# A change to a kernel

A Trainium2 kernel in Tile. Each change is traced through the code before it is run; then its result is given, and at the end why.

## The inputs

From the reference program:

~~~python
D_MODEL = 1024
BATCH = 1
SEQ = 512
DEPTH = 1
N_META = 16
POOL_WIDTH = D_MODEL // 2
POOL_WINDOWS = (2, 4, 8, 16)
POOL_GROUP = POOL_WIDTH // len(POOL_WINDOWS)
N_HEADS = 8
HEAD_DIM = 64
ATTN_WIDTH = N_HEADS * HEAD_DIM
Q_BLOCK = 128
RMS_EPS = 1e-6
IN_SIZES = (POOL_WIDTH, POOL_WIDTH, ATTN_WIDTH, ATTN_WIDTH, ATTN_WIDTH, ATTN_WIDTH, N_HEADS, D_MODEL, D_MODEL)
N_IN = 2 * POOL_WIDTH + 4 * ATTN_WIDTH + N_HEADS + 2 * D_MODEL
N_HEADS_2 = D_MODEL // HEAD_DIM
N_SB_HEADS = N_HEADS_2 // 2
N_CA_HEADS = N_HEADS_2 - N_SB_HEADS
D_SB = N_SB_HEADS * HEAD_DIM
D_CA = N_CA_HEADS * HEAD_DIM
D_IN = 3 * D_SB + 3 * D_CA
D_FF = 4 * D_MODEL
CHUNK = 64
LEFT_CHUNKS = 8
BAND = (LEFT_CHUNKS + 1) * CHUNK
REL_CLIP = 128
N_REL = 2 * REL_CLIP + 1
EPS = 1e-6
NEG_INF = -1e30
_drawn_inputs = setup_inputs
def setup_inputs(seed=0):
    out = dict(first_inputs(seed))
    for name, value in second_inputs(seed + 1).items():
        if name != "x":
            out[name + "_2"] = value
    return out
def setup_inputs(seed=0):
    import zlib
    import numpy as np
    out = dict(_drawn_inputs(seed))
    spreads = {}
    factors = {'meta_tokens': 3.465,
     'norm_g': 6.23,
     'final_norm_g': 2.872,
     'g_norm1_2': 8.0,
     'g_q_2': 8.0,
     'g_k_2': 8.0,
     'rel_bias_2': 8.0,
     'g_norm2_2': 8.0,
     'b_ada_2': 3.408}
    for name, (base, spread) in spreads.items():
        noise = np.random.default_rng([zlib.crc32(name.encode()), seed]).standard_normal(out[name].shape)
        drawn = base * np.exp(spread * noise) if base else spread * noise
        out[name] = __import__('jax').numpy.asarray(drawn.astype(out[name].dtype))
    for name, factor in factors.items():
        out[name] = (out[name] * factor).astype(out[name].dtype)
    return out
~~~

## The kernel

This version passes the check below. Parts that the changes do not touch are left out, as marked.

~~~python
from contextlib import ExitStack
import concourse.bass as bass
import concourse.tile as tile
from concourse import mybir
from concourse._compat import with_exitstack
from concourse.masks import make_identity
F32 = mybir.dt.float32
F32R = mybir.dt.float32r
AF = mybir.ActivationFunctionType
OP = mybir.AluOpType
AX = mybir.AxisListType
PSUM = bass.MemoryType.PSUM
D = 1024
S = 512
NM = 16
NP = S + NM
KT = D // 128
FF = 4 * D
NEG = -1e30
EPS = 1e-6
IN_N = 5128
C_U, C_ZP, C_Q, C_K, C_V, C_ZA, C_F, C_GP, C_GA = 0, 512, 1024, 1536, 2048, 2560, 3072, 3080, 4104
SHARE1 = 0.5
SHARE2 = 0.9
LAG_SB = 2
LAT_SM = 2600.0
LAT_SB = 4000.0
LAT_PV = 1000.0
def f(ap):
    return ap.bitcast(F32)
@with_exitstack
def hybrid_then_adaln_block(ctx, tc, a, out, tap=None):
    nc = tc.nc
    pe, act, dve, pool, sp = nc.tensor, nc.scalar, nc.vector, nc.gpsimd, nc.sync
    consts = ctx.enter_context(tc.tile_pool(name="consts", bufs=1))
    wts = ctx.enter_context(tc.tile_pool(name="wts", bufs=1))
    resid = ctx.enter_context(tc.tile_pool(name="resid", bufs=1))
    hpool = ctx.enter_context(tc.tile_pool(name="hpool", bufs=1))
    small = ctx.enter_context(tc.tile_pool(name="small", bufs=1))
    pbank = ctx.enter_context(tc.tile_pool(name="pbank", bufs=1, space=PSUM))
    def bank():
        return pbank.tile([128, 512], F32, name="ps", tag="ps", bufs=8)
    ctx.enter_context(tc.manual_schedule(engines={mybir.EngineType.PE}))
    done = {}
    clk = [0.0]
    def mark(name, late=2200.0):
        done[name] = clk[0] + late
    def at(t):
        return ("@", t)
    def ripe_at(need):
        if need is None:
            return 0.0
        return need[1] if need[0] == "@" else done.get(need, float("inf"))
    def weave(*streams):
        share, streams = [x[0] for x in streams], [x[1] for x in streams]
        n = len(streams)
        spent, need, live = [0.0] * n, [None] * n, [True] * n
        while any(live):
            up = [q for q in range(n) if live[q]]
            ready = [q for q in up if ripe_at(need[q]) <= clk[0]]
            if not ready:
                clk[0] = min(ripe_at(need[q]) for q in up)
                assert clk[0] < float("inf"), need
                continue
            q = min(ready, key=lambda q: spent[q] / share[q])
            need[q] = None
            try:
                got = next(streams[q])
            except StopIteration:
                live[q] = False
                continue
            if isinstance(got, tuple):
                need[q] = got
            else:
                spent[q] += got
                clk[0] += got
    def run(gen):
        weave((1.0, gen))
    def sm(shape, name, bufs=4):
        return small.tile(shape, F32, name=name, tag=name, bufs=bufs)
    def rows(x, r0, n, width, c0, ncols, step=None):
        step = width if step is None else step
        return bass.AP(tensor=x.tensor, offset=x.offset + r0 * width + c0, ap=[[step, n], [1, ncols]])
    def wcols(x, width, c0, ncols, kt=KT, r0=0):
        return bass.AP(tensor=x.tensor, offset=x.offset + r0 * width + c0,
                       ap=[[width, 128], [128 * width, kt], [1, ncols]])
    def bcast(x, off, n, parts=128):
        return bass.AP(tensor=x.tensor, offset=x.offset + off, ap=[[0, parts], [1, n]])
    lo_turn = [0]
    def lo_of(dst, raw, hi, eng=None):
        (eng or pool).tensor_tensor(dst, raw, f(hi), op=OP.subtract)
    def split(dst_hi, dst_lo, raw, eng=None):
        act.copy(dst_hi, raw)
        lo_of(dst_lo, raw, dst_hi, eng)
    def weights(aps, shape, hi=None, lo=None):
        raw = wts.tile([128] + shape, F32, name="wr", tag="wr", bufs=4)
        if len(aps) == 1:
            sp.dma_start(raw, aps[0])
        else:
            n = shape[0] // len(aps)
            for i, x in enumerate(aps):
                sp.dma_start(raw[:, i * n:(i + 1) * n, :], x)
        if hi is None:
            hi = wts.tile([128] + shape, F32R, name="wh", tag="wh", bufs=3)
            lo = wts.tile([128] + shape, F32R, name="wl", tag="wl", bufs=3)
        lo_turn[0] += 1
        split(hi, lo, raw, dve if lo_turn[0] % 4 == 0 else pool)
        return hi, lo
    def mm3(ps, lh, ll, rh, rl, start, stop):
        pe.matmul(ps, lh, rh, start=start, stop=False)
        pe.matmul(ps, lh, rl, start=False, stop=False)
        pe.matmul(ps, ll, rh, start=False, stop=stop)
    def rstd(r, ss, n):
        parts = ss.shape[0]
        ms, y, t = (sm([128, 1], x)[:parts] for x in ("rs_m", "rs_y", "rs_t"))
        dve.tensor_scalar(ms, ss, -0.5 / n, -0.5 * EPS, op0=OP.mult, op1=OP.add)
        act.activation(y, ss, AF.Ln, scale=1.0 / n, bias=eps_c[:parts])
        act.activation(y, y, AF.Exp, scale=-0.5)
        dve.tensor_scalar(t, y, y, ms, op0=OP.mult, op1=OP.mult)
        dve.scalar_tensor_tensor(r, t, 1.5, y, op0=OP.add, op1=OP.mult)
        return r
    act.preload_act_table_set("natural_log_exp_and_others")
    eps_c = consts.tile([128, 1], F32, name="eps_c")
    pool.memset(eps_c, EPS)
    ident = consts.tile([128, 128], F32, name="ident")
    make_identity(nc, ident)
    ones_f = consts.tile([128, 128], F32, name="ones_f")
    pool.memset(ones_f, 1.0)
    nones = consts.tile([128, 128], F32R, name="nones")
    dve.tensor_scalar(nones, ones_f, -1.0, None, op0=OP.mult)
    sel = consts.tile([104, 8], F32R, name="sel")
    dve.memset(f(sel), 0.0)
    for q in (0, 32, 64, 96):
        dve.tensor_scalar(sel[q:q + 8, :], ident[q:q + 8, q:q + 8], -1.0, None, op0=OP.mult)
    NV = 78
    V_G1, V_G2, V_PS, V_BA, V_C, V_GQ, V_GK = 0, 8, 16, 20, 68, 76, 77
    vc = consts.tile([128, NV], F32, name="vc")
    mod = consts.tile([128, 48], F32, name="mod")
    scl = consts.tile([128, 4, 8], F32, name="scl")
    def load_vecs():
        vrow = wt([NV, 128], "T")
        for x, r0, n in ((a["g_norm1_2"], V_G1, 8), (a["g_norm2_2"], V_G2, 8), (a["pool_scale"], V_PS, 4),
                         (a["b_ada_2"], V_BA, 48), (a["c_2"], V_C, 8)):
            sp.dma_start(vrow[r0:r0 + n, :], rows(x, 0, n, 128, 0, 128))
        for x, r0 in ((a["g_q_2"], V_GQ), (a["g_k_2"], V_GK)):
            for q in range(2):
                sp.dma_start(vrow[r0:r0 + 1, 64 * q:64 * q + 64], rows(x, 0, 1, 64, 0, 64))
        ps = bank()
        pe.transpose(ps[:, :NV], vrow, ident[:NV, :NV])
        dve.tensor_copy(vc, ps[:, :NV])
        c = vc[:, V_C:V_C + 8]
        e = sm([128, 8], "csilu", 1)
        act.activation(e, c, AF.Exp, scale=-1.0)
        dve.tensor_scalar(e, e, 1.0, None, op0=OP.add)
        dve.reciprocal(e, e)
        dve.tensor_tensor(c, c, e, op=OP.mult)
        dve.tensor_scalar(vc[:, V_GQ:V_GQ + 1], vc[:, V_GQ:V_GQ + 1], 0.125, None, op0=OP.mult)
    ada_acc = {}
    def ada(v, k):
        raw = wts.tile([128, D], F32, name="wr", tag="wr", bufs=4)
        sp.dma_start(raw, rows(a["w_ada_2"], 128 * k, 128, 6 * D, v * D, D))
        cs = vc[:, V_C + k:V_C + k + 1]
        if k == 0:
            ada_acc[v] = consts.tile([128, D], F32, name="ada", tag="ada", bufs=1)
            dve.tensor_scalar(ada_acc[v], raw, cs, None, op0=OP.mult)
        else:
            dve.scalar_tensor_tensor(ada_acc[v], raw, cs, ada_acc[v], op0=OP.mult, op1=OP.add)
        if k < KT - 1:
            return
        acc = ada_acc[v]
        if v in (2, 5):
            gt = gtp[v]
            for n in range(2):
                ps = bank()
                pe.matmul(ps, ones_f, acc[:, 512 * n:512 * n + 512], start=True, stop=True)
                dve.tensor_tensor(gt[n], ps, gt[n], op=OP.add)
            return
        ps = bank()
        for j in range(8):
            pe.matmul(ps[:, j:j + 1], acc[:, 128 * j:128 * j + 128], ones_f[:, :1], start=True, stop=True)
        dve.tensor_tensor(mod[:, 8 * v:8 * v + 8], ps[:, :8], vc[:, V_BA + 8 * v:V_BA + 8 * v + 8], op=OP.add)
        if v in (1, 4):
            g = vc[:, V_G1:V_G1 + 8] if v == 1 else vc[:, V_G2:V_G2 + 8]
            dve.scalar_tensor_tensor(scl[:, v // 2, :], mod[:, 8 * v:8 * v + 8], 1.0, g,
                                     op0=OP.add, op1=OP.mult)
    gtp = {}
    xr = [resid.tile([128, D], F32, name="xr", tag="xr", bufs=4) for _ in range(4)]
    def sigmoid(dst, ps):
        act.activation(dst, ps, AF.Abs)
        act.activation(dst, dst, AF.Exp, scale=-1.0)
        act.activation(dst, dst, AF.Ln, bias=1.0)
        dve.scalar_tensor_tensor(dst, ps, 0.0, dst, op0=OP.min, op1=OP.subtract)
        act.activation(dst, dst, AF.Exp)
    todo = []
    def ada_step(n=1):
        for _ in range(n):
            if todo:
                ada(*todo.pop(0))
    work = ctx.enter_context(tc.tile_pool(name="work", bufs=1))
    dram = ctx.enter_context(tc.tile_pool(name="dram", bufs=1, space=bass.MemoryType.DRAM))
    BUFS = {"QK": 2, "PT": 3, "Y": 4, "V": 1, "T": 6, "Z": 2, "PTm": 2, "strip": 1, "Cm": 1, "yt": 1, "Vm": 1}
    def wt(shape, tag, dt=F32):
        return work.tile(shape, dt, name=tag, tag=tag, bufs=BUFS[tag])
    def gated(shape, tag, late, dt=F32):
        t = wt(shape, tag, dt)
        dve.tensor_copy(t[:, :1], late[:shape[0], :1])
        return t
    tri_f = wt([128, 128], "T")
    pool.affine_select(tri_f, ones_f, pattern=[[-1, 128]], base=0, channel_multiplier=1,
                       compare_op=OP.is_ge, fill=0.0)
    ntri = consts.tile([128, 128], F32R, name="ntri")
    dve.tensor_scalar(ntri, tri_f, -1.0, None, op0=OP.mult)
    strip = wt([128, NP], "strip")
    pool.memset(strip, 0.0)
    pool.affine_select(strip, strip, pattern=[[-1, NP]], base=384 + NM, channel_multiplier=1,
                       compare_op=OP.is_ge, fill=NEG)
    Cm = wt([104, NP], "Cm", F32R)
    dve.memset(f(Cm), 0.0)
    x_meta = wt([128, D], "PT")[:NM]
    sp.dma_start(x_meta, a["meta_tokens"])
    gnb = wt([128, D], "QK")
    sp.dma_start(xr[0], rows(a["x"], 0, 128, D, 0, D))
    sp.dma_start(gnb, bcast(a["norm_g"], 0, D))
    wv = {}
    wvt = {}
    def load_wv(i):
        n = 256 + 8 * i
        hi = wt([128, KT, n], "Y", F32R)
        lo = wt([128, KT, n], "Y", F32R)
        for j in range(2):
            weights([wcols(a["w_in"], IN_N, C_V + 256 * i + 128 * j, 128)], [KT, 128],
                    hi[:, :, 128 * j:128 * j + 128], lo[:, :, 128 * j:128 * j + 128])
        if i:
            raw = wt([128, KT, 8], "T")
            sp.dma_start(raw, wcols(a["w_in"], IN_N, C_F, 8))
            split(hi[:, :, 256:264], lo[:, :, 256:264], raw)
        wv[i] = (hi, lo)
    load_wv(0)
    for t in range(1, 4):
        sp.dma_start(xr[t], rows(a["x"], 128 * t, 128, D, 0, D))
        if t == 1:
            load_wv(1)
    bfb = sm([128, 8], "bfb", 1)
    sp.dma_start(bfb, bcast(a["b_forget"], 0, 8))
    hh = [hpool.tile([128, 4, NP], F32R, name="hh", tag="h", bufs=4) for _ in range(2)]
    hl = [hpool.tile([128, 4, NP], F32R, name="hl", tag="h", bufs=4) for _ in range(2)]
    def h_of(k, c0, n):
        return hh[k // 4][:, k % 4, c0:c0 + n], hl[k // 4][:, k % 4, c0:c0 + n]
    def first_norm(x, np_, c0):
        xn = wt([128, D], "PT")[:np_]
        ss = sm([128, 1], "ss")[:np_]
        act.activation(xn, x, AF.Square, accum_out=ss)
        r = rstd(sm([128, 1], "rs_r")[:np_], ss, D)
        dve.scalar_tensor_tensor(xn, x, r, gnb[:np_], op0=OP.mult, op1=OP.mult)
        for b in range(2):
            ps = bank().rearrange("p (k n) -> p k n", k=4)
            for k in range(4):
                pe.transpose(ps[:, k, :np_], xn[:, 512 * b + 128 * k:512 * b + 128 * k + 128], ident[:np_, :np_])
            act.copy(hh[b][:, :, c0:c0 + np_], ps[:, :, :np_])
            dve.tensor_tensor(hl[b][:, :, c0:c0 + np_], ps[:, :, :np_], f(hh[b][:, :, c0:c0 + np_]),
                              op=OP.subtract)
    V = wt([128, 4, 512], "V")
    Vm = wt([NM, 512], "Vm")
    fl = sm([128, 5, 8], "fl", 1)
    dve.memset(fl, 0.0)
    def v_tile(t):
        c0, np_ = (0, NM) if t == 4 else (NM + 128 * t, 128)
        dst = Vm if t == 4 else V[:, t, :]
        for i in range(2):
            ps = bank()
            wh, wl = wv[i]
            for k in range(KT):
                h, l = h_of(k, c0, np_)
                mm3(ps[:np_, :256 + 8 * i], h, l, wh[:, k, :], wl[:, k, :], k == 0, k == KT - 1)
            act.copy(dst[:, 256 * i:256 * i + 256], ps[:np_, :256])
            if i:
                dve.tensor_tensor(fl[:np_, t, :], ps[:np_, 256:264], bfb[:np_], op=OP.add)
    first_norm(xr[0], 128, NM)
    first_norm(x_meta, NM, 0)
    first_norm(xr[1], 128, NM + 128)
    v_tile(0)
    v_tile(4)
    first_norm(xr[2], 128, NM + 256)
    v_tile(1)
    first_norm(xr[3], 128, NM + 384)
    v_tile(2)
    v_tile(3)
    load_vecs()
    UT = wt([128, NP], "T")
    pool.memset(UT, 1.0)
    pool.affine_select(UT, UT, pattern=[[1, NP]], base=0, channel_multiplier=-1, compare_op=OP.is_ge, fill=0.0)
    UTr = wt([128, NP], "T", F32R)
    dve.tensor_copy(UTr, UT)
    ab = sm([128, 40], "fab", 1)
    lf = sm([128, 40], "flf", 1)
    flv = fl.rearrange("p t h -> p (t h)")
    act.activation(ab, flv, AF.Abs)
    act.activation(ab, ab, AF.Exp, scale=-1.0)
    act.activation(ab, ab, AF.Ln, bias=1.0)
    dve.scalar_tensor_tensor(lf, flv, 0.0, ab, op0=OP.min, op1=OP.subtract)
    lfh = small.tile([128, 5, 8], F32R, name="lfh")
    lfl = small.tile([128, 5, 8], F32R, name="lfl")
    act.copy(lfh.rearrange("p t h -> p (t h)"), lf)
    dve.tensor_tensor(lfl.rearrange("p t h -> p (t h)"), lf, f(lfh.rearrange("p t h -> p (t h)")), op=OP.subtract)
    cr, cm = bank(), bank()
    for i, part in enumerate((lfh, lfl)):
        pe.matmul(cm[:8, :NM], part[:NM, 4, :], UTr[:NM, :NM], start=i == 0, stop=i == 1)
        pe.matmul(cr[:8, :], part[:NM, 4, :], UTr[:NM, NM:], start=i == 0, stop=False)
    for i, part in enumerate((lfh, lfl)):
        for t in range(4):
            pe.matmul(cr[:8, 128 * t:], part[:, t, :], UTr[:, :S - 128 * t], start=False, stop=i == 1 and t == 3)
    for src, c0, n in ((cm, 0, NM), (cr, NM, S)):
        for q in (0, 64):
            act.copy(Cm[q:q + 8, c0:c0 + n], src[:8, :n])
            dve.tensor_tensor(Cm[q + 32:q + 40, c0:c0 + n], src[:8, :n], f(Cm[0:8, c0:c0 + n]), op=OP.subtract)
    if tap: tap("fl", flv); tap("V0", V[:, 3, :]); tap("hh", f(hh[0][:, 1, :])); tap("hl", f(hl[0][:, 1, :])); tap("Cm", f(Cm))
    def mtile(c0, cols, src, width, out_cb):
        wh, wl = weights([wcols(src, width, c0, 128)], [KT, 128])
        for i, (q0, n) in enumerate(cols):
            ps = bank()
            for k in range(KT):
                h, l = h_of(k, q0, n)
                mm3(ps[:, :n], wh[:, k, :], wl[:, k, :], h, l, k == 0, k == KT - 1)
                yield n / 0.8
            out_cb(i, ps)
    REAL = [(NM, 512)]
    ALL = [(0, 264), (264, 264)]
# ... lines 328 to 331 left out
    QK, SZ = {}, {}
    def w_in_tile(c0, cols, cb):
        return mtile(c0, cols, a["w_in"], IN_N, cb)
    def qk1(p):
        qk = wt([128, 2080], "QK", F32R)
        qh, ql, kh, kl = QK[p] = qk[:, 0:512], qk[:, 512:1024], qk[:, 1024:1552], qk[:, 1552:2080]
        def q_out(_, ps):
            act.activation(qh, ps, AF.Copy, scale=0.125)
            dve.scalar_tensor_tensor(ql, ps, 0.125, f(qh), op0=OP.mult, op1=OP.subtract)
        def k_out(i, ps):
            s = slice(264 * i, 264 * i + 264)
            act.copy(kh[:, s], ps[:, :264])
            dve.tensor_tensor(kl[:, s], ps[:, :264], f(kh[:, s]), op=OP.subtract)
        yield from w_in_tile(C_Q + 128 * p, REAL, q_out)
        yield from w_in_tile(C_K + 128 * p, ALL, k_out)
        mark(("qk", p))
    def za(p):
        def out_cb(_, ps):
            SZ[p] = wt([128, 512], "Z")
            sigmoid(SZ[p], ps)
            dve.tensor_tensor(SZ[p], SZ[p], ps, op=OP.mult)
        yield from w_in_tile(C_ZA + 128 * p, REAL, out_cb)
        mark(("za", p))
    def attn1():
        units = [(p, i, e) for p in range(4) for i in range(4) for e in range(2)]
        st, P = {}, {}
        def scores(p, i, e):
            qh, ql, kh, kl = QK[p]
            r, c = slice(64 * e, 64 * e + 64), slice(64 * e, 64 * e + 40)
            cs = sel[c, 2 * p + e:2 * p + e + 1].to_broadcast([40, 128])
            if i == 0:
                st[p, e] = (wt([128, 4, 512], "PT"), wt([NM, 512], "PTm"))
            L = NM + 128 * (i + 1)
            x = P[p, i, e] = wt([128, NP], "T")
            nmx, sums = sm([128, 1], "nmx"), sm([128, 1], "sums")
            t, low = 0, 3.0e38
            for c0, n in ((0, L),) if i < 3 else ((0, 264), (264, 264)):
                N = max(n, 256)
                ps = bank()
                mm3(ps[:, :N], qh[r, 128 * i:128 * i + 128], ql[r, 128 * i:128 * i + 128],
                    kh[r, c0:c0 + N], kl[r, c0:c0 + N], True, False)
                pe.matmul(ps[:, :N], cs, Cm[c, c0:c0 + N], start=False, stop=True)
                m0 = 384 - 128 * i + c0
                dve.tensor_tensor_reduce(x[:, c0:c0 + n], ps[:, :n], strip[:, m0:m0 + n], scale=-1.0,
                                         scalar=low, op0=OP.add, op1=OP.min, accum_out=nmx)
                if c0 == 0 and i == 3:
                    low, nmx = nmx, sm([128, 1], "nmx")
                t += 4 * N / 2.4
            act.activation(x[:, :L], x[:, :L], AF.Exp, scale=-1.0, bias=nmx, accum_out=sums)
            dve.reciprocal(sums, sums)
            dve.tensor_scalar(x[:, :L], x[:, :L], sums, None, op0=OP.mult)
            return t
# ... lines 384 to 413 left out
        LAG = 2
# ... lines 415 to 431 left out
    PW = []
    U = {}
    def u_tile(g):
        u = U[g] = wt([128, NP], "T")
        def out_cb(i, ps):
            act.copy(u[:, 264 * i:264 * i + 264], ps[:, :264])
# ... lines 438 to 445 left out
        pp = resid.tile([128, 2, 512], F32R, name="xp", tag="xr", bufs=4)
        U[g] = (pp[:, 0, :], pp[:, 1, :])
        split(*U[g], pf, dve)
    def zp(g):
        sz = resid.tile([128, 512], F32, name="xz", tag="xr", bufs=4)
        def out_cb(_, ps):
            sigmoid(sz, ps)
            dve.tensor_tensor(sz, sz, ps, op=OP.mult)
        yield from w_in_tile(C_ZP + 128 * g, REAL, out_cb)
        ps = bank()
        mm3(ps, PW[0][:, g, :], PW[1][:, g, :], *U[g], True, True)
        yield 650
        dve.scalar_tensor_tensor(sz, ps, vc[:, V_PS + g:V_PS + g + 1], sz, op0=OP.mult, op1=OP.mult)
        split(yph[:, g, :], ypl[:, g, :], sz, dve)
    mh, ml = [], []
    def ups(m):
        up = weights([wcols(a["w_up_pool"], D, 128 * m, 128, 4), wcols(a["w_up_attn"], D, 128 * m, 128, 4)], [8, 128])
        parts = []
        sgs = resid.tile([128, 2, 512], F32, name="xs", tag="xr", bufs=4)
        for b, (c, yh, yl) in enumerate(((C_GP, yph, ypl), (C_GA, yah, yal))):
            sg = sgs[:, b, :]
            yield from w_in_tile(c + 128 * m, REAL, lambda _, ps, sg=sg: sigmoid(sg, ps))
            parts.append(sg)
        for b, (c, yh, yl) in enumerate(((C_GP, yph, ypl), (C_GA, yah, yal))):
            if m == 0 and b:
                yield ("attn1",)
            ps = bank()
            for k in range(4):
                mm3(ps, up[0][:, 4 * b + k, :], up[1][:, 4 * b + k, :], yh[:, k, :], yl[:, k, :], k == 0, k == 3)
                yield 650
            dve.tensor_tensor(parts[b], ps, parts[b], op=OP.mult)
        if m % 4 == 0:
            mh.append(wt([128, 4, 512], "QK", F32R))
            ml.append(wt([128, 4, 512], "PT", F32R))
        mf = parts[1]
        dve.tensor_tensor(mf, parts[0], parts[1], op=OP.add)
        split(mh[m // 4][:, m % 4, :], ml[m // 4][:, m % 4, :], mf, dve)
    def dense1():
        for p in range(4):
            yield from za(p)
            ada_step()
            if p < 3:
                yield from qk1(p + 1)
                ada_step(2)
        raw = wts.tile([128, 4, 128], F32, name="wr", tag="wr", bufs=4)
        sp.dma_start(raw, bass.AP(tensor=a["pool_w"].tensor, offset=a["pool_w"].offset,
                                  ap=[[128, 128], [128 * 128, 4], [1, 128]]))
        pw = resid.tile([128, 2, 4, 128], F32R, name="pw", tag="xr", bufs=4)
        PW[:] = [pw[:, 0], pw[:, 1]]
        split(*PW, raw, dve)
        yield from u_tile(0)
        ada_step()
        for g in range(4):
            if g < 3:
                yield from u_tile(g + 1)
                ada_step()
            yield from zp(g)
            ada_step()
        for m in range(8):
            yield from ups(m)
            ada_step(2)
    todo += [(v, k) for v in (0, 1, 3, 4) for k in range(8)]
    run(qk1(0))
    weave((SHARE1, attn1()), (1.0, dense1()))
    ada_step(32)
    def col_norm(tts, t, hh_, hl_, gcol, bcol):
        for b in range(4):
            ps = bank().rearrange("p (k n) -> p k n", k=2)
            t32 = tmp([128, 2, 256])
            for q in range(2):
                k = 2 * b + q
                for i, tt in enumerate(tts):
                    pe.transpose(ps[:, q, 128 * i:128 * i + 128], t[i][k // 4][:, 128 * (k % 4):128 * (k % 4) + 128], ident)
                if q:
                    act.activation(t32[:, q, :], ps[:, q, :], AF.Identity, scale=gcol[:, k:k + 1], bias=bcol[:, k:k + 1])
                else:
                    dve.tensor_scalar(t32[:, q, :], ps[:, q, :], gcol[:, k:k + 1], bcol[:, k:k + 1], op0=OP.mult, op1=OP.add)
            o = (slice(None), slice((2 * b) % 4, (2 * b) % 4 + 2), slice(128 * tts[0], 128 * tts[0] + 256))
            act.copy(hh_[b // 2][o], t32)
            dve.tensor_tensor(hl_[b // 2][o], t32, f(hh_[b // 2][o]), op=OP.subtract)
    CACHED = (4, 5, 6, 7)
    def rows_mm(pss, tts, w, k, ml_of, start, stop):
        for i, tt in enumerate(tts):
            c = slice(128 * tt, 128 * tt + 128)
            h, l = ml_of(k)
            for n in range(2):
                s = slice(512 * n, 512 * n + 512)
                mm3(pss[i][n], h[:, c], l[:, c], w[0][:, s], w[1][:, s], start, stop)
    def rows_weights(w, k, kept=None, tags=None):
        hi = lo = None
        if k in CACHED and kept is not None:
            q = (k - 4) // 2
            if k % 2 == 0:
                kept[q] = (wt([128, 2, D], tags[2 * q], F32R), wt([128, 2, D], tags[2 * q + 1], F32R))
            hi, lo = kept[q][0][:, k % 2, :], kept[q][1][:, k % 2, :]
        return weights([rows(w, 128 * k, 128, D, 0, D)], [D], hi, lo)
    def rows_second(tts, w, of, kept, middle):
        pss = [[bank(), bank()] for _ in tts]
        order = CACHED + (0, 1, 2, 3)
        for n, k in enumerate(order):
            q = (k - 4) // 2
            ws = (kept[q][0][:, k % 2, :], kept[q][1][:, k % 2, :]) if k in CACHED else rows_weights(w, k)
            rows_mm(pss, tts, ws, k, of, n == 0, n == KT - 1)
            clk[0] += 2560
            if n == 5:
                middle()
        return pss
    h2h = [hpool.tile([128, 4, 512], F32R, name="h2h", tag="h", bufs=4) for _ in range(2)]
    h2l = [hpool.tile([128, 4, 512], F32R, name="h2l", tag="h", bufs=4) for _ in range(2)]
    gfb = wt([128, D], "V")
    sp.dma_start(gfb, bcast(a["final_norm_g"], 0, D))
    def tmp(shape):
        return wt(shape, "T")
    def joint_norm(tts, pss):
# ... lines 560 to 582 left out
    y1_d = dram.tile([S, D], F32, name="y1_d")
    xr = []
    for t in range(4):
        x = resid.tile([128, D], F32, name="xr", tag="xr", bufs=4)
# ... lines 587 to 591 left out
    def m_of(k):
        return mh[k // 4][:, k % 4, :], ml[k // 4][:, k % 4, :]
# ... lines 594 to 601 left out
    hh, hl = h2h, h2l
    def load_gt(v, late):
        gtp[v] = [gated([128, 512], "PTm", late) for _ in range(2)]
        for n in range(2):
            sp.dma_start(gtp[v][n], bcast(a["b_ada_2"], v * D + 512 * n, 512))
    w_in2 = a["w_in_2"]
    late = f(mh[1][:, 1, :1])
# ... lines 609 to 620 left out
    V2 = [resid.tile([128, D], F32, name="V2", tag="xr", bufs=4) for _ in range(4)]
    MX = [None, None]
    def v2_weights(c):
        vh, vl = wt([128, KT, 256], "Y", F32R), wt([128, KT, 256], "Y", F32R)
        base = (1024, 1280, 2560, 2816)[c]
        for j in range(2):
            weights([wcols(w_in2, 3 * D, base + 128 * j, 128)], [KT, 128],
                    vh[:, :, 128 * j:128 * j + 128], vl[:, :, 128 * j:128 * j + 128])
        return vh, vl
    def v2_tile(c, t, w):
        ps = bank()
        for k in range(KT):
            h, l = h_of(k, 128 * t, 128)
            mm3(ps[:, :256], h, l, w[0][:, k, :], w[1][:, k, :], k == 0, k == KT - 1)
            yield 325
        act.copy(V2[t][:, 256 * c:256 * c + 256], ps[:, :256])
    def v2_chunk(c):
        pss = [bank() for _ in range(4)]
        base = (1024, 1280, 2560, 2816)[c]
        for kk in range(2):
            wh, wl = weights([wcols(w_in2, 3 * D, base, 256, 4, 512 * kk)], [4, 256])
            for t in range(4):
                for q in range(4):
                    k = 4 * kk + q
                    h, l = h_of(k, 128 * t, 128)
                    mm3(pss[t][:, :256], h, l, wh[:, q, :], wl[:, q, :], k == 0, k == KT - 1)
                    yield 325
                if kk:
                    act.copy(V2[t][:, 256 * c:256 * c + 256], pss[t][:, :256])
# ... lines 650 to 652 left out
    def qk0_half(q):
        for i in range(2):
            for k in range(KT):
                h, l = h_of(k, 256 * q, 256)
                mm3(pq0[i][:, 256 * q:256 * q + 256], w_in2_0[i][0][:, k, :], w_in2_0[i][1][:, k, :], h, l, k == 0, k == KT - 1)
                yield 325
# ... lines 659 to 664 left out
    SOFF = (0, 512, 896, 1152)
    WOFF = (0, 512, 896, 1152)
    QK2 = {}
    def w_in2_tile(c0, cb):
        return mtile(c0, [(0, 512)], w_in2, 3 * D, cb)
    def qk2_sb(p):
        qk = wt([128, 2048], "QK", F32R)
        qh, ql, kh, kl = QK2[p] = [qk[:, 512 * i:512 * i + 512] for i in range(4)]
        def q_out(_, ps):
            act.activation(qh, ps, AF.Copy, scale=0.125)
            dve.scalar_tensor_tensor(ql, ps, 0.125, f(qh), op0=OP.mult, op1=OP.subtract)
        def k_out(_, ps):
            act.copy(kh, ps)
            dve.tensor_tensor(kl, ps, f(kh), op=OP.subtract)
        if p == 0:
            q_out(0, pq0[0])
            k_out(0, pq0[1])
        else:
            yield from w_in2_tile(128 * p, q_out)
            yield from w_in2_tile(512 + 128 * p, k_out)
        mark(("qk2", p))
    def qk2_ca():
        wait = []
        def norm():
            ps, sq, sqs, hi, lo, i, p, _ = wait.pop()
            pn = bank()
            pe.matmul(pn, bd, sqs[0], start=True, stop=False)
            pe.matmul(pn, bd, sqs[1], start=False, stop=True)
            yield 432
            dve.tensor_scalar(sq, pn, 1.0 / 64, EPS, op0=OP.mult, op1=OP.add)
            act.activation(sq, sq, AF.Ln)
            act.activation(sq, sq, AF.Exp, scale=-0.5)
            dve.scalar_tensor_tensor(sq, ps, vc[:, V_GQ + i:V_GQ + i + 1], sq, op0=OP.mult, op1=OP.mult)
            split(hi, lo, sq, dve)
            if i:
                mark(("qk2", 4 + p), 4500.0)
        for n in range(8):
            p, i = n // 2, n % 2
            if i == 0:
                qk = wt([128, 2048], "QK", F32R)
                QK2[4 + p] = [qk[:, 512 * j:512 * j + 512] for j in range(4)]
            def out_cb(_, ps):
                sq, sqs = wt([128, 512], "T"), [wt([128, 512], "PTm", F32R) for _ in range(2)]
                act.activation(sq, ps, AF.Square)
                split(sqs[0], sqs[1], sq, dve)
                wait.append((ps, sq, sqs, *QK2[4 + p][2 * i:2 * i + 2], i, p, clk[0] + 2600))
            for got in w_in2_tile(1536 + 512 * i + 128 * p, out_cb):
                yield got
                if wait and clk[0] >= wait[0][-1]:
                    yield from norm()
            if n < 7:
                ada_step()
        yield at(wait[0][-1])
        yield from norm()
    def pv2(p, W):
        po = bank()
        for j in range(4):
            n = 512 - 128 * j
            for e in range(2):
                hc = slice(128 * p + 64 * e, 128 * p + 64 * e + 64)
                pe.matmul(po[64 * e:64 * e + 64, 128 * j:], V2[j][:, hc], W[e][:, WOFF[j]:WOFF[j] + n],
                          start=j == 0, stop=j == 3)
            yield 0.89 * n
        act.copy(MX[p // 4][:, p % 4, :], po)
        mark(("mx", p), 1500.0)
    def attn_sb():
        units = [(p, j, e) for p in range(4) for j in (3, 2, 1, 0) for e in range(2)]
        st, Z = {}, {}
        def first(p, j, e):
            qh, ql, kh, kl = QK2[p]
            r = slice(64 * e, 64 * e + 64)
            if j == 3:
                st[p, e] = (wt([128, 1408], "Y", F32R), wt([128, 1408], "Y", F32R), wt([128, 1280], "PT"))
                for x in st[p, e][:2]:
                    pool.memset(f(x[:, 1152:1280]), 0.0)
            sh, sl, _ = st[p, e]
            c0 = 128 * j
# ... lines 742 to 756 left out
        def second(p, j, e):
# ... lines 758 to 761 left out
            for part in (sh, sl):
                for j2 in range(3, j - 1, -1):
                    d0 = min(128 * j2, 256)
                    t += (512 - d0) / 2.4
                    pe.matmul(ps[:, d0:], ntri if j2 == j else nones, part[:, SOFF[j2]:SOFF[j2] + 512 - d0],
                              start=False, stop=part is sl and j2 == j, skip_group_check=True)
            act.activation(WT[:, WOFF[j]:WOFF[j] + n], ps[:, c0:], AF.Exp)
            return t
        LAG = LAG_SB
        ripe = {}
        for n in range(len(units) + LAG + 1):
            if n < len(units):
                p, j, e = units[n]
                if j == 3 and e == 0:
                    yield ("qk2", p)
                yield first(p, j, e)
                ripe[n] = clk[0] + LAT_SB
            if 0 <= n - LAG < len(units):
                yield at(ripe[n - LAG])
                yield second(*units[n - LAG])
            m = n - LAG - 1
            if m >= 0 and m % 8 == 7:
                p = m // 8
                yield at(clk[0] + LAT_PV)
                yield from pv2(p, [st[p, e][2] for e in range(2)])
    def attn_ca():
        units = [(p, i, e) for p in range(4) for i in range(4) for e in range(2)]
        st, P = {}, {}
        def scores(p, i, e):
            qh, ql, kh, kl = QK2[4 + p]
            r = slice(64 * e, 64 * e + 64)
            h = 2 * p + e
            if i == 0:
                bs = gated([128, 512], "Z", QK2[4 + p][3].bitcast(F32))
                sp.dma_start(bs, rows(a["band"], 128 * h, 128, 512, 0, 512))
                pool.memset(bs[:64, 448:], NEG)
                st[p, e] = (bs, wt([128, 1280], "PT"))
            bs = st[p, e][0]
            L = 128 * (i + 1)
            N = max(L, 256)
            ps = bank()
            mm3(ps[:, :N], qh[r, 128 * i:128 * i + 128], ql[r, 128 * i:128 * i + 128], kh[r, :N], kl[r, :N], True, True)
            x = P[p, i, e] = wt([128, 512], "T")
            nmx, sums = sm([128, 1], "nmx"), sm([128, 1], "sums")
            dve.tensor_tensor_reduce(x[:, :L], ps[:, :L], bs[:, 384 - 128 * i:512], scale=-1.0,
                                     scalar=3.0e38, op0=OP.add, op1=OP.min, accum_out=nmx)
            act.activation(x[:, :L], x[:, :L], AF.Exp, scale=-1.0, bias=nmx, accum_out=sums)
            dve.reciprocal(sums, sums)
            dve.tensor_scalar(x[:, :L], x[:, :L], sums, None, op0=OP.mult)
            return 3 * N / 2.4
        def turn(p, i, e):
            x = P.pop((p, i, e))
            PT = st[p, e][1]
            pt = bank().rearrange("p (j n) -> p j n", j=4)
            for j in range(i + 1):
                pe.transpose(pt[:, j, :], x[:, 128 * j:128 * j + 128], ident)
            for j in range(i + 1):
                o = WOFF[j] + 128 * (i - j)
                if (i + j) % 2:
                    act.copy(PT[:, o:o + 128], pt[:, j, :])
                else:
                    dve.tensor_copy(PT[:, o:o + 128], pt[:, j, :])
            return 110 * (i + 1)
        LAG = 2
        ripe = {}
        for n in range(len(units) + LAG + 1):
            if n < len(units):
                p, i, e = units[n]
                if i == 0 and e == 0:
                    yield ("qk2", 4 + p)
                yield scores(p, i, e)
                ripe[n] = clk[0] + LAT_SM
            if 0 <= n - LAG < len(units):
                yield at(ripe[n - LAG])
                yield turn(*units[n - LAG])
            m = n - LAG - 1
            if m >= 0 and m % 8 == 7:
                p = m // 8
                yield at(clk[0] + LAT_PV)
                yield from pv2(4 + p, [st[p, e][1] for e in range(2)])
    def attn2():
        MX[0] = wt([128, 4, 512], "V")
        yield from attn_sb()
        MX[1] = wt([128, 4, 512], "Y")
        yield from attn_ca()
    def dense2():
        for p in range(1, 4):
            yield from qk2_sb(p)
        for c in (2, 3):
            yield from v2_chunk(c)
        yield from qk2_ca()
        load_gt(2, f(QK2[7][3]))
        ada_step(8)
        yield from wo_first()
    mxh, mxl = [], []
    kept2 = {}
    pss_o = []
    def x_of(k):
        return mxh[k // 4][:, k % 4, :], mxl[k // 4][:, k % 4, :]
    def wo_first():
        for dst in (mxh, mxl):
            dst += [hpool.tile([128, 4, 512], F32R, name="mxs", tag="h", bufs=4) for _ in range(2)]
        def mx_split(k):
            yield ("mx", k)
            split(*x_of(k), MX[k // 4][:, k % 4, :], dve)
        pss_o.extend([[bank(), bank()] for _ in range(2)])
        yield from mx_split(0)
        for k in range(KT):
            if k < 6:
                yield from mx_split(k + 1)
            elif k == 7:
                yield from mx_split(7)
                yield at(clk[0] + 1600)
            rows_mm(pss_o, hts[0], rows_weights(a["w_o_2"], k, kept2, ["Y", "Y", "Y", "PT"]), k, x_of, k == 0, k == KT - 1)
            yield 2560
    todo += [(2, k) for k in range(8)]
# ... lines 878 to 904 left out
    xr = []
    for t in range(4):
        x = resid.tile([128, D], F32, name="xr", tag="xr", bufs=4)
# ... lines 908 to 917 left out
    for tag, n in [("PT", 1), ("V", 1), ("Y", 4), ("h", 2)]:
        for _ in range(n):
            t = wt([128, 4, 512], tag) if tag != "h" else hpool.tile([128, 4, 512], F32, name="hid", tag="h", bufs=4)
            hid += [t[:, q, :] for q in range(4)]
    def hid_out(ft, srcs):
        t1 = tmp([128, 512])
        n = 512 // len(srcs)
        for i, ps in enumerate(srcs):
            s = slice(n * i, n * i + n)
            act.activation(t1[:, s], ps[:, :n], AF.Relu)
        act.activation(hid[ft], t1, AF.Square)
    w1x = a["w1_2"]
    first = [weights([wcols(w1x, FF, 128 * ft, 128)], [KT, 128]) for ft in range(3)]
    halves = [[], [], []]
    for q in range(2):
        for ft in range(3):
            ps = bank()
            for k in range(KT):
                h, l = h_of(k, 256 * q, 256)
                mm3(ps[:, :256], first[ft][0][:, k, :], first[ft][1][:, k, :], h, l, k == 0, k == KT - 1)
            halves[ft].append(ps)
        if q == 0:
# ... lines 940 to 942 left out
    todo += [(5, k) for k in range(8)]
    for ft in range(3, 32):
        run(mtile(128 * ft, [(0, 512)], w1x, FF, lambda _, ps: hid_out(ft, [ps])))
        if ft % 3 == 0:
            ada_step()
    if tap: tap("hid", hid[30])
    gt = gtp[5]
    po = [[bank(), bank()] for _ in range(2)] + [[bank(), bank()] for _ in range(2)]
    LAST = 3
    def w2_mm(ft, t, n, hs, ws):
        c, s = slice(128 * t, 128 * t + 128), slice(512 * n, 512 * n + 512)
        mm3(po[t][n], hs[0][:, c], hs[1][:, c], ws[0][:, s], ws[1][:, s], ft == 0, ft == 31)
    held = []
    for ft in range(32):
        ws = weights([rows(a["w2_2"], 128 * ft, 128, D, 0, D)], [D])
        hs = wt([128, 512], "T", F32R), wt([128, 512], "T", F32R)
        split(hs[0], hs[1], hid[ft], dve)
        held.append((hs, ws))
        if ft < 32 - LAST:
# ... lines 962 to 964 left out
    for t in range(4):
        for n in range(2):
            for ft in range(32 - LAST, 32):
                w2_mm(ft, t, n, *held[ft])
            s = slice(512 * n, 512 * n + 512)
            ot = hpool.tile([128, 512], F32, name="ot", tag="h", bufs=4)
            dve.tensor_tensor(ot, po[t][n], gt[n], op=OP.mult)
            dve.tensor_tensor(ot, ot, xr[t][:, s], op=OP.add)
            sp.dma_start(rows(out, 128 * t, 128, D, 512 * n, 512, D), ot)
_INS = ["x", "meta_tokens", "norm_g", "w_in", "b_forget", "pool_w", "pool_scale", "w_up_pool", "w_up_attn", "w_out",
        "final_norm_g", "c_2", "g_norm1_2", "w_in_2", "g_q_2", "g_k_2", "w_o_2", "g_norm2_2", "w1_2", "w2_2",
        "w_ada_2", "b_ada_2"]
def kernel(**inputs):
# ... lines 978 to 984 left out
    aps = {n: nc.dram_tensor(f"in_{n}_dram", x.shape, mybir.dt.from_np(x.dtype), kind="ExternalInput").ap()
           for n, x in arrays.items()}
    out = nc.dram_tensor("out_0_dram", (1, S, D), F32, kind="ExternalOutput").ap()
# ... lines 988 to 992 left out
~~~

## The check

Each version is built for the chip and then run in the instruction-level simulator with its race detector on. The run must end, and the outputs must be finite and agree with the reference within bounds. A version can fail by a data race, a semaphore race, a deadlock, NaN or inf, wrong values, a read of memory that it has not written, or a refusal by the build. The simulator fills memory that was never written with NaN and refuses most reads of bytes that still belong to an earlier tile. Tile gives a tile its slot at its first write; tiles of one tag take their slots in the order in which the code first writes them, while other ready work may be reordered; a deadlock over slots is found when the kernel is built.

## Change 1, to the kernel above

~~~diff
--- before.py
+++ after.py
@@ -21,9 +21,9 @@
 IN_N = 5128
 C_U, C_ZP, C_Q, C_K, C_V, C_ZA, C_F, C_GP, C_GA = 0, 512, 1024, 1536, 2048, 2560, 3072, 3080, 4104
 SHARE1 = 0.5
-SHARE2 = 0.9
+SHARE2 = 0.7
 LAG_SB = 2
-LAT_SM = 2600.0
+LAT_SM = 3200.0
 LAT_SB = 4000.0
 LAT_PV = 1000.0
 def f(ap):
@@ -92,7 +92,7 @@
     def split(dst_hi, dst_lo, raw, eng=None):
         act.copy(dst_hi, raw)
         lo_of(dst_lo, raw, dst_hi, eng)
-    def weights(aps, shape, hi=None, lo=None):
+    def weights(aps, shape, hi=None, lo=None, eng=None):
         raw = wts.tile([128] + shape, F32, name="wr", tag="wr", bufs=4)
         if len(aps) == 1:
             sp.dma_start(raw, aps[0])
@@ -104,7 +104,7 @@
             hi = wts.tile([128] + shape, F32R, name="wh", tag="wh", bufs=3)
             lo = wts.tile([128] + shape, F32R, name="wl", tag="wl", bufs=3)
         lo_turn[0] += 1
-        split(hi, lo, raw, dve if lo_turn[0] % 4 == 0 else pool)
+        split(hi, lo, raw, eng or (dve if lo_turn[0] % 4 == 0 else pool))
         return hi, lo
     def mm3(ps, lh, ll, rh, rl, start, stop):
         pe.matmul(ps, lh, rh, start=start, stop=False)
@@ -169,6 +169,12 @@
             return
         acc = ada_acc[v]
         if v in (2, 5):
+            ada_last[v] = acc
+            return
+        ada_end(v, acc)
+    ada_last = {}
+    def ada_end(v, acc):
+        if v in (2, 5):
             gt = gtp[v]
             for n in range(2):
                 ps = bank()
@@ -217,41 +223,38 @@
     Cm = wt([104, NP], "Cm", F32R)
     dve.memset(f(Cm), 0.0)
     x_meta = wt([128, D], "PT")[:NM]
-    sp.dma_start(x_meta, a["meta_tokens"])
-    gnb = wt([128, D], "QK")
+    gn = wt([1, D], "QK")
     sp.dma_start(xr[0], rows(a["x"], 0, 128, D, 0, D))
-    sp.dma_start(gnb, bcast(a["norm_g"], 0, D))
+    sp.dma_start(gn, rows(a["norm_g"], 0, 1, D, 0, D))
     wv = {}
-    wvt = {}
     def load_wv(i):
         n = 256 + 8 * i
         hi = wt([128, KT, n], "Y", F32R)
         lo = wt([128, KT, n], "Y", F32R)
         for j in range(2):
-            weights([wcols(a["w_in"], IN_N, C_V + 256 * i + 128 * j, 128)], [KT, 128],
-                    hi[:, :, 128 * j:128 * j + 128], lo[:, :, 128 * j:128 * j + 128])
+            s = slice(4 * j, 4 * j + 4)
+            weights([wcols(a["w_in"], IN_N, C_V + 256 * i, 256, 4, 512 * j)], [4, 256],
+                    hi[:, s, :256], lo[:, s, :256], dve if i == j == 0 else None)
         if i:
             raw = wt([128, KT, 8], "T")
             sp.dma_start(raw, wcols(a["w_in"], IN_N, C_F, 8))
             split(hi[:, :, 256:264], lo[:, :, 256:264], raw)
         wv[i] = (hi, lo)
-    load_wv(0)
-    for t in range(1, 4):
-        sp.dma_start(xr[t], rows(a["x"], 128 * t, 128, D, 0, D))
-        if t == 1:
-            load_wv(1)
     bfb = sm([128, 8], "bfb", 1)
     sp.dma_start(bfb, bcast(a["b_forget"], 0, 8))
     hh = [hpool.tile([128, 4, NP], F32R, name="hh", tag="h", bufs=4) for _ in range(2)]
     hl = [hpool.tile([128, 4, NP], F32R, name="hl", tag="h", bufs=4) for _ in range(2)]
     def h_of(k, c0, n):
         return hh[k // 4][:, k % 4, c0:c0 + n], hl[k // 4][:, k % 4, c0:c0 + n]
-    def first_norm(x, np_, c0):
+    def x_stats(x, np_):
         xn = wt([128, D], "PT")[:np_]
         ss = sm([128, 1], "ss")[:np_]
         act.activation(xn, x, AF.Square, accum_out=ss)
-        r = rstd(sm([128, 1], "rs_r")[:np_], ss, D)
-        dve.scalar_tensor_tensor(xn, x, r, gnb[:np_], op0=OP.mult, op1=OP.mult)
+        return xn, rstd(sm([128, 1], "rs_r")[:np_], ss, D)
+    def first_norm(x, np_, c0, xn, r):
+        for b in range(2):
+            s = slice(512 * b, 512 * b + 512)
+            dve.scalar_tensor_tensor(xn[:, s], x[:, s], r, gnb[b][:np_], op0=OP.mult, op1=OP.mult)
         for b in range(2):
             ps = bank().rearrange("p (k n) -> p k n", k=4)
             for k in range(4):
@@ -275,44 +278,35 @@
             act.copy(dst[:, 256 * i:256 * i + 256], ps[:np_, :256])
             if i:
                 dve.tensor_tensor(fl[:np_, t, :], ps[:np_, 256:264], bfb[:np_], op=OP.add)
-    first_norm(xr[0], 128, NM)
-    first_norm(x_meta, NM, 0)
-    first_norm(xr[1], 128, NM + 128)
-    v_tile(0)
-    v_tile(4)
-    first_norm(xr[2], 128, NM + 256)
-    v_tile(1)
-    first_norm(xr[3], 128, NM + 384)
-    v_tile(2)
-    v_tile(3)
+            yield
+    x0 = x_stats(xr[0], 128)
+    gnb = [bank(), bank()]
+    for b in range(2):
+        pe.matmul(gnb[b], ones_f[:1], gn[:, 512 * b:512 * b + 512], start=True, stop=True)
+    load_wv(0)
+    sp.dma_start(xr[1], rows(a["x"], 128, 128, D, 0, D))
+    first_norm(xr[0], 128, NM, *x0)
+    vt = [v_tile(t) for t in range(5)]
+    next(vt[0])
+    x1 = x_stats(xr[1], 128)
+    load_wv(1)
+    sp.dma_start(x_meta, a["meta_tokens"])
+    for t in range(2, 4):
+        sp.dma_start(xr[t], rows(a["x"], 128 * t, 128, D, 0, D))
+    first_norm(xr[1], 128, NM + 128, *x1)
+    next(vt[0])
+    next(vt[1])
+    first_norm(xr[2], 128, NM + 256, *x_stats(xr[2], 128))
+    next(vt[1])
+    first_norm(x_meta, NM, 0, *x_stats(x_meta, NM))
+    for t in (2, 4):
+        next(vt[t])
+        next(vt[t])
+        if t == 2:
+            first_norm(xr[3], 128, NM + 384, *x_stats(xr[3], 128))
+    next(vt[3])
+    next(vt[3])
     load_vecs()
-    UT = wt([128, NP], "T")
-    pool.memset(UT, 1.0)
-    pool.affine_select(UT, UT, pattern=[[1, NP]], base=0, channel_multiplier=-1, compare_op=OP.is_ge, fill=0.0)
-    UTr = wt([128, NP], "T", F32R)
-    dve.tensor_copy(UTr, UT)
-    ab = sm([128, 40], "fab", 1)
-    lf = sm([128, 40], "flf", 1)
-    flv = fl.rearrange("p t h -> p (t h)")
-    act.activation(ab, flv, AF.Abs)
-    act.activation(ab, ab, AF.Exp, scale=-1.0)
-    act.activation(ab, ab, AF.Ln, bias=1.0)
-    dve.scalar_tensor_tensor(lf, flv, 0.0, ab, op0=OP.min, op1=OP.subtract)
-    lfh = small.tile([128, 5, 8], F32R, name="lfh")
-    lfl = small.tile([128, 5, 8], F32R, name="lfl")
-    act.copy(lfh.rearrange("p t h -> p (t h)"), lf)
-    dve.tensor_tensor(lfl.rearrange("p t h -> p (t h)"), lf, f(lfh.rearrange("p t h -> p (t h)")), op=OP.subtract)
-    cr, cm = bank(), bank()
-    for i, part in enumerate((lfh, lfl)):
-        pe.matmul(cm[:8, :NM], part[:NM, 4, :], UTr[:NM, :NM], start=i == 0, stop=i == 1)
-        pe.matmul(cr[:8, :], part[:NM, 4, :], UTr[:NM, NM:], start=i == 0, stop=False)
-    for i, part in enumerate((lfh, lfl)):
-        for t in range(4):
-            pe.matmul(cr[:8, 128 * t:], part[:, t, :], UTr[:, :S - 128 * t], start=False, stop=i == 1 and t == 3)
-    for src, c0, n in ((cm, 0, NM), (cr, NM, S)):
-        for q in (0, 64):
-            act.copy(Cm[q:q + 8, c0:c0 + n], src[:8, :n])
-            dve.tensor_tensor(Cm[q + 32:q + 40, c0:c0 + n], src[:8, :n], f(Cm[0:8, c0:c0 + n]), op=OP.subtract)
     if tap: tap("fl", flv); tap("V0", V[:, 3, :]); tap("hh", f(hh[0][:, 1, :])); tap("hl", f(hl[0][:, 1, :])); tap("Cm", f(Cm))
     def mtile(c0, cols, src, width, out_cb):
         wh, wl = weights([wcols(src, width, c0, 128)], [KT, 128])
@@ -505,7 +499,34 @@
             yield from ups(m)
             ada_step(2)
     todo += [(v, k) for v in (0, 1, 3, 4) for k in range(8)]
+    UT = wt([128, NP], "T")
+    pool.memset(UT, 1.0)
+    pool.affine_select(UT, UT, pattern=[[1, NP]], base=0, channel_multiplier=-1, compare_op=OP.is_ge, fill=0.0)
+    UTr = wt([128, NP], "T", F32R)
+    dve.tensor_copy(UTr, UT)
+    ab = sm([128, 40], "fab", 1)
+    lf = sm([128, 40], "flf", 1)
+    flv = fl.rearrange("p t h -> p (t h)")
+    act.activation(ab, flv, AF.Abs)
+    act.activation(ab, ab, AF.Exp, scale=-1.0)
+    act.activation(ab, ab, AF.Ln, bias=1.0)
+    dve.scalar_tensor_tensor(lf, flv, 0.0, ab, op0=OP.min, op1=OP.subtract)
+    lfh = small.tile([128, 5, 8], F32R, name="lfh")
+    lfl = small.tile([128, 5, 8], F32R, name="lfl")
+    act.copy(lfh.rearrange("p t h -> p (t h)"), lf)
+    dve.tensor_tensor(lfl.rearrange("p t h -> p (t h)"), lf, f(lfh.rearrange("p t h -> p (t h)")), op=OP.subtract)
     run(qk1(0))
+    cr, cm = bank(), bank()
+    for i, part in enumerate((lfh, lfl)):
+        pe.matmul(cm[:8, :NM], part[:NM, 4, :], UTr[:NM, :NM], start=i == 0, stop=i == 1)
+        pe.matmul(cr[:8, :], part[:NM, 4, :], UTr[:NM, NM:], start=i == 0, stop=False)
+    for i, part in enumerate((lfh, lfl)):
+        for t in range(4):
+            pe.matmul(cr[:8, 128 * t:], part[:, t, :], UTr[:, :S - 128 * t], start=False, stop=i == 1 and t == 3)
+    for src, c0, n in ((cm, 0, NM), (cr, NM, S)):
+        for q in (0, 64):
+            act.copy(Cm[q:q + 8, c0:c0 + n], src[:8, :n])
+            dve.tensor_tensor(Cm[q + 32:q + 40, c0:c0 + n], src[:8, :n], f(Cm[0:8, c0:c0 + n]), op=OP.subtract)
     weave((SHARE1, attn1()), (1.0, dense1()))
     ada_step(32)
     def col_norm(tts, t, hh_, hl_, gcol, bcol):
@@ -685,6 +706,7 @@
         mark(("qk2", p))
     def qk2_ca():
         wait = []
+        load_strips(0, f(h2l[1][:, 3, 384:385]))
         def norm():
             ps, sq, sqs, hi, lo, i, p, _ = wait.pop()
             pn = bank()
@@ -698,6 +720,8 @@
             split(hi, lo, sq, dve)
             if i:
                 mark(("qk2", 4 + p), 4500.0)
+            elif p:
+                load_strips(p, f(hi))
         for n in range(8):
             p, i = n // 2, n % 2
             if i == 0:
@@ -712,8 +736,6 @@
                 yield got
                 if wait and clk[0] >= wait[0][-1]:
                     yield from norm()
-            if n < 7:
-                ada_step()
         yield at(wait[0][-1])
         yield from norm()
     def pv2(p, W):
@@ -784,19 +806,23 @@
                 p = m // 8
                 yield at(clk[0] + LAT_PV)
                 yield from pv2(p, [st[p, e][2] for e in range(2)])
+    strips = {}
+    def load_strips(p, late):
+        for h in (2 * p, 2 * p + 1):
+            bs = strips[h] = gated([128, 512], "Z", late)
+            dve.memset(bs[:64, 448:], NEG)
+            sp.dma_start(bs[:, :448], rows(a["band"], 128 * h, 128, 512, 0, 448))
+            sp.dma_start(bs[64:, 448:], rows(a["band"], 128 * h + 64, 64, 512, 448, 64))
     def attn_ca():
-        units = [(p, i, e) for p in range(4) for i in range(4) for e in range(2)]
+        units = [(p, i, e) for p in range(4) for e in range(2) for i in range(4)]
         st, P = {}, {}
         def scores(p, i, e):
             qh, ql, kh, kl = QK2[4 + p]
             r = slice(64 * e, 64 * e + 64)
             h = 2 * p + e
             if i == 0:
-                bs = gated([128, 512], "Z", QK2[4 + p][3].bitcast(F32))
-                sp.dma_start(bs, rows(a["band"], 128 * h, 128, 512, 0, 512))
-                pool.memset(bs[:64, 448:], NEG)
-                st[p, e] = (bs, wt([128, 1280], "PT"))
-            bs = st[p, e][0]
+                st[p, e] = (None, wt([128, 1280], "PT"))
+            bs = strips[h]
             L = 128 * (i + 1)
             N = max(L, 256)
             ps = bank()
@@ -848,10 +874,11 @@
         for p in range(1, 4):
             yield from qk2_sb(p)
         for c in (2, 3):
+            ada_step(4)
             yield from v2_chunk(c)
         yield from qk2_ca()
         load_gt(2, f(QK2[7][3]))
-        ada_step(8)
+        ada_end(2, ada_last[2])
         yield from wo_first()
     mxh, mxl = [], []
     kept2 = {}
@@ -946,6 +973,7 @@
         if ft % 3 == 0:
             ada_step()
     if tap: tap("hid", hid[30])
+    ada_end(5, ada_last[5])
     gt = gtp[5]
     po = [[bank(), bank()] for _ in range(2)] + [[bank(), bank()] for _ in range(2)]
     LAST = 3
~~~

### Trace

1. Diff, in order.
 - `SHARE2` becomes 0.7 and `LAT_SM` 3200, so the PE issue order in `weave` shifts.
 - `weights` gains `eng`.
 - `ada` for v=2 and v=5 stores `ada_last`, and `ada_end` does the matmuls later (tag "ada", 1 slot; banks).
 - `gnb` becomes two PSUM banks filled from `gn` [1,1024] (QK); `x_meta` is loaded later (PT).
 - `load_wv` uses [4,256] pieces (wr, Y).
 - `first_norm` is split into `x_stats` and the rest; `v_tile` becomes a generator.
 - The forget-gate block moves around `run(qk1(0))` (T, two banks, Cm).
 - `load_strips` fills Z tiles early, and `attn_ca` goes head by head.
 - Ada steps move ahead of the v2 chunks; `ada_end(2)` and `ada_end(5)` are called explicitly.

2. `gnb`: `pe.matmul(gnb[b], ones_f[:1], gn[:, 512*b:...])` has K=1, M=128, N=512, all F32, and fills one 2 KiB bank. Both operands start at partition 0. Each output element is 1·g, so every partition receives the row. The consumer `scalar_tensor_tensor(xn[:, s], x[:, s], r, gnb[b][:np_])` has one PSUM tensor input; the Trainium skill's PSUM page allows VectorE at most one. The pointer scalar r is in SBUF. Legal.

3. Do the two held banks starve the eight? In the prologue each `first_norm` takes 2 banks and each `v_tile` trip 1, all drained by ACT/DVE with no later PE dependency. The gnb banks are last read in the norm of xr[3], before `load_vecs`. No cycle.

4. PT order (3 slots) by first write: xn0, xn1, x_meta, xn2, xn_meta, xn3. xn2 needs xn0's slot, whose transposes were issued in `first_norm(xr[0])`. xn_meta needs xn1's slot, and `first_norm(xr[1])` is earlier. xn3 takes xn2's slot or one of the meta slots, whose readers are all earlier. `x_meta` is DMA-written before `x_stats(x_meta, NM)`. rs_r has 4 slots and at most two live. Closed.

5. `load_wv`: for j=1, `wcols(..., 256, 4, 512)` reads rows 512..1023 as four k tiles of 256 columns into `hi[:, 4:8, :256]`; j=0 covers k 0..3. The raw tile is [128,4,256], still 4 KiB. Columns 256:264 are filled for i=1. The positional `dve` lands in `eng`. All of wh and wl is written.

6. `v_tile`: the `yield` is inside `for i`, so each tile needs two `next` calls. vt[0] runs once before `load_wv(1)` and once after, and only the second reads wv[1]. vt[1] runs twice after norm 1. vt[2] runs after norm 2, vt[4] after the meta norm, vt[3] after norm 3, which is inside the t==2 trip. Every column of hh/hl read is written first, and all five rows of fl get written (row 4 on 16 partitions, the rest zero from the memset).

7. Forget block: UT and UTr hold two of six T slots across `qk1(0)`, which takes no T. cr/cm matmuls follow `run(qk1(0))`, and Cm is written before `weave` starts `attn1`, its reader. The `tap("fl", flv)` line now precedes the assignment of flv, but it is under `if tap:`, default None. The body of `kernel` is partly left out.

8. Ada: do 8 steps for v=2 exist before `ada_last[2]` is read? `ada_step(4)` runs for c=2 and c=3, so k=0..7 and the last step sets it. `todo += [(2, k)...]` comes after the earlier list was drained. Four raws per call fit four wr slots, and DVE frees each. `load_gt(2, ...)` precedes `ada_end(2, ...)`, so `gtp[2]` exists. For v=5: ft=3,6,...,30 gives 10 steps, at least 8. The single "ada" slot is freed by `ada_end(2)` before (5,0). `ada_end(5)` takes 2 banks, drained into gt by DVE before the eight `po` banks need them. Where gtp[5] is loaded is left out, but the old code used it at ft=24, earlier than now.

9. Strips: who writes all of bs? Memset fills [:64, 448:512]; DMAs fill [:, :448] and [64:, 448:]. The gated copy touches column 0, which the DMA then overwrites in order. The second DMA's offset is (128h+64)·512+448, correct. `late` is h2l's column 384 (shape [128,1]), or `f(hi)` just split. Nothing is unwritten.

10. Z has 2 slots. `load_strips(1)` may be written in the code before the scores of p=0 that read strips 0 and 1. Is there a cycle? The gated copy waits for those scores' DVE reduces. These need QK2[4], PE scores and strips 0/1, none of which need strip 2. DVE and SP work is not manually ordered, so the waiting copy need not stand in front. On PE the order is fixed, and only scores of p=1 feed a strip-2 reader. The late read holds QK2[5], which its own scores hold anyway. No cycle. Is `strips[h]` defined at use? `("qk2", 4+p)` is marked by the i=1 norm, after the i=0 norm called `load_strips(p)`; p=0 is called at the generator's start.

11. Does share 0.7 let dense2 run so far ahead that banks wait on QK slots (2)? Estimated costs: attn_sb about 9800 per p (`first` and `second` partly left out), attn_ca about 6900 per p; dense qk2_sb 10240 each, v2 chunks 10400 each, qk2_ca 5120 per n. q of p=2 ends at dense 15360, attention near 10750, so p=0's scores are about past. q of p=3 ends near 25600, attention 17900, p=1's scores nearly finished; at most a bank or two waits. QK2[5] near 66900, with sb p=3 over by then. QK2[6] near 77400, with ca p=0's scores about past by then. Slack remains, and v2_chunk's four banks come after k(3) is evacuable.

12. `attn_ca` order: units are (p,0,0)..(p,3,0),(p,0,1)..; `i == 0 and e == 0` is still the first unit of each p, and m%8==7 still ends it. PT: head e=1 of p+1 first writes PT at the turn of unit 8p+12, after pv2(p) at n=8p+10. Three slots hold e0, e1 and the next e0. The `kept2` PT tile at k=6 comes after ("mx",6), i.e. after pv2 of ca p=2 freed two slots; one goes to kept and one to p=3 e=1. Closed.

13. `LAT_SM` 3200 in attn1 (partly left out): units of roughly 900 at one third of the clock are 2700 apart, and a lag of two is 5400, above 3200, so the interleave hardly changes.

14. Weighing: no certain fault was found. The riskiest new access is the early Z write of `load_strips(p)`; step 10's lack of a return edge closes it, with `bufs` 2 and the `("qk2", 4 + p)` mark. The residual risk is a slot or bank deadlock from the new PE order with partly unseen lines. The forecast is that it passes.

Verdict before the run: it passes the check (chance of passing: 80 in 100).

### Result

The version passed the check.

## Why change 1 passed

A near version read memory that it had not written, or went out of bounds:

~~~text
RuntimeError: Attempt to read data for sbuf tensor QK_5473 (id: 661) accessed memory that's potentially conflicting with
  - QK_4655 (line 209, id: 587)
~~~

From that version to this one:

~~~diff
--- before.py
+++ after.py
@@ -707,4 +707,5 @@
     def qk2_ca():
         wait = []
+        load_strips(0, f(h2l[1][:, 3, 384:385]))
         def norm():
             ps, sq, sqs, hi, lo, i, p, _ = wait.pop()
@@ -720,4 +721,6 @@
             if i:
                 mark(("qk2", 4 + p), 4500.0)
+            elif p:
+                load_strips(p, f(hi))
         for n in range(8):
             p, i = n // 2, n % 2
@@ -734,6 +737,4 @@
                 if wait and clk[0] >= wait[0][-1]:
                     yield from norm()
-            if i == 0:
-                load_strips(p, f(QK2[4 + p][1]) if p else f(h2l[1][:, 3, 384:385]))
         yield at(wait[0][-1])
         yield from norm()
~~~

The easiest place to break is the tile that gates the strips. `gated` copies `late[:shape[0], :1]` into the new Z tile, so those bytes must already be written in code order.

In the passing version, `norm()` runs `split(hi, lo, sq, dve)` and only then `elif p: load_strips(p, f(hi))`. For i = 0, `hi` is the high part of q in that pair's QK tile, just filled by `act.copy`. For p = 0 the gate is `h2l`, finished long before.

The near version called `load_strips` at the end of the trip for i = 0 with `f(QK2[4 + p][1])`. `out_cb` had written only `sq` and `sqs` and appended to `wait` there. The norm that writes `hi` and `lo` runs during the next trip. For p = 1 the copy therefore read a QK tile with no write before it, whose bytes still belonged to an older QK tile. The message says this of `QK_5473` against `QK_4655`; that `QK_5473` is the p = 1 tile is likely, since the message names no pair index.

The deciding rule: Tile gives a tile its slot at its first write, and the simulator refuses most reads of bytes that still belong to an earlier tile. The old kernel was protected because `attn_ca` gated on `QK2[4 + p][3]` only after `yield ("qk2", 4 + p)`, a mark set after the k split.

The trace in hindsight. The forecast was right. Step 9 decided it, with "`f(hi)` just split. Nothing is unwritten."; step 14 instead ranked the Z slots as riskiest.

Step 11 is false in at least two numbers: "QK2[5] near 66900" and "QK2[6] near 77400" omit the norms. The first writes follow 51520 + 3·5120 + 2·432 = 67744 and 51520 + 5·5120 + 4·432 = 78848, later than step 11 has them, so the slack grows. Step 7 overcounts: the last reader of UT is the copy into UTr, before `run(qk1(0))`, so only UTr has to stay across it.

Step 11 also rests on about 9800 per p, from partly left-out `first` and `second`, and step 13 on partly left-out `attn1`. The pass settles the open doubt about slot and bank deadlock for this build, and step 10's Z order; it settles nothing about the chip.

To carry over. When a tile's load is gated on a copy from another tile, and the gate moves into a generator with deferred work, check that the write of the gating tile stands before the copy in code order, not merely that its views have been created.
